# A change to a kernel

A Trainium2 kernel in Tile for eight cores. Each change is traced through the code before it is run; then its result is given, and at the end why.

## The inputs

From the reference program:

~~~python
D_MODEL = 2048
BATCH = 1
SEQ = 256
DEPTH = 1
CHUNK = 64
N_META = 16
D_MIX = D_MODEL
ATTN_WIDTH = D_MIX // 2
N_DIFF_HEADS = 8
DIFF_HEAD_DIM = ATTN_WIDTH // (2 * N_DIFF_HEADS)
V_HEAD_DIM = 2 * DIFF_HEAD_DIM
ROT_DIM = DIFF_HEAD_DIM // 4
ROPE_THETA = 500000.0
Q_BLOCK = 128
SSD_WIDTH = D_MIX - ATTN_WIDTH
SSD_HEAD_DIM = 64
N_SSD_HEADS = SSD_WIDTH // SSD_HEAD_DIM
N_SSD_GROUPS = 2
HEADS_PER_GROUP = N_SSD_HEADS // N_SSD_GROUPS
D_STATE = 128
CONV_WIDTH = 4
CONV_DIM = SSD_WIDTH + 2 * N_SSD_GROUPS * D_STATE
D_FF = 5632
EPS = 1e-6
IN_PROJ_DIM = 3 * ATTN_WIDTH + SSD_WIDTH + CONV_DIM + N_SSD_HEADS
kernel_name = "hymba_diffattn_ssd_macaron_block"
_first_inputs = setup_float32
~~~

The reference program's inputs, by name, type and shape, before any split over the cores:

~~~text
x: bfloat16 [1, 256, 2048]
meta_tokens: bfloat16 [16, 2048]
ffn1_norm: bfloat16 [1, 2048]
ffn1_w_gate: bfloat16 [1, 2048, 5632]
ffn1_w_up: bfloat16 [1, 2048, 5632]
ffn1_w_down: bfloat16 [1, 5632, 2048]
mix_norm: bfloat16 [1, 2048]
w_in: bfloat16 [1, 2048, 5648]
q_norm: bfloat16 [1, 64]
k_norm: bfloat16 [1, 64]
lambda_q1: bfloat16 [1, 64]
lambda_k1: bfloat16 [1, 64]
lambda_q2: bfloat16 [1, 64]
lambda_k2: bfloat16 [1, 64]
attn_out_norm: bfloat16 [1, 128]
conv_w: bfloat16 [1, 4, 1536]
conv_b: bfloat16 [1, 1536]
dt_bias: bfloat16 [1, 16]
a_log: bfloat16 [1, 16]
d_skip: bfloat16 [1, 16]
ssd_norm: bfloat16 [1, 1024]
w_out: bfloat16 [1, 2048, 2048]
ffn2_norm: bfloat16 [1, 2048]
ffn2_w_gate: bfloat16 [1, 2048, 5632]
ffn2_w_up: bfloat16 [1, 2048, 5632]
ffn2_w_down: bfloat16 [1, 5632, 2048]
~~~

## The kernel

This version passes the check below. Parts that the changes do not touch are left out, as marked.

~~~python
from contextlib import ExitStack
import numpy as np
import ml_dtypes
from concourse import mybir
import concourse.bass as bass
F32 = mybir.dt.float32
BF = mybir.dt.bfloat16
AF = mybir.ActivationFunctionType
OP = mybir.AluOpType
AX = mybir.AxisListType
RG = [list(range(8))]
T = 272
NM = 16
TS = (0, 16, 144)
OWN = ((0, 16), (16, 144), (144, 272))
FFC = 704
EPS = 1e-6
NEG = -1e30
def input_shard_spec():
    c = ("core_a", "core_b", "hbm")
    col = (None, None, c)
    return {
        "ffn1_w_gate": col, "ffn1_w_up": col, "ffn1_w_down": col,
        "ffn2_w_gate": col, "ffn2_w_up": col, "ffn2_w_down": col,
        "w_out": col,
    }
def _consts():
    bf = ml_dtypes.bfloat16
    ident = np.eye(128, dtype=np.float32)
    tri = np.triu(np.ones((128, 128), np.float32))
    ct = np.concatenate([tri, np.ones((128, 256), np.float32)], axis=1)
    negm = np.where(tri > 0, 0.0, NEG).astype(np.float32)
    blk = np.zeros((128, 128), np.float32)
    blk[:64, :64] = 1.0 / 64
    blk[64:, 64:] = 1.0 / 64
    perm = np.zeros((128, 128), np.float32)
    for b in (0, 64):
        for i in range(8):
            perm[b + 8 + i, b + i] = 1.0
            perm[b + i, b + 8 + i] = 1.0
    am = np.zeros((128, 64), np.float32)
    am[:64, :] = NEG
    big = np.concatenate([ident, ct, -negm, blk, perm, am], axis=1).astype(bf)
    inv = np.power(500000.0, -np.arange(0, 16, 2, dtype=np.float32) / 16)
    ang = np.arange(T, dtype=np.float32)[:, None] * inv[None, :]
    cos, sin = np.cos(ang).T, np.sin(ang).T
    C = np.ones((128, T), np.float32)
    S = np.zeros((128, T), np.float32)
    for b in (0, 64):
        C[b:b + 8] = cos
        C[b + 8:b + 16] = cos
        S[b:b + 8] = -sin
        S[b + 8:b + 16] = sin
    valid = np.ones((128, 8), np.float32)
    valid[16:, 0:2] = 0.0
    rope = np.concatenate([C, S, valid], axis=1).astype(np.float32)
    return big, rope
def kernel(tc, ins, outs):
    nc = tc.nc
    ET = mybir.EngineType
    with tc.manual_schedule(engines={ET.PE, ET.Activation, ET.Pool, ET.SP}):
        _body(tc, nc, ins, outs)
def _body(tc, nc, ins, outs):
    big_np, rope_np = _consts()
    big_d = nc.inline_tensor(big_np, name="cbig")
    rope_d = nc.inline_tensor(rope_np, name="crope")
    TT = nc.vector.tensor_tensor
    TSc = nc.vector.tensor_scalar
    STT = nc.vector.scalar_tensor_tensor
    mm = nc.tensor.matmul
    with tc.sbuf_pool(name="wp", bufs=3) as wp, tc.sbuf_pool(name="cp", bufs=1) as cp, \
            tc.psum_pool(name="pp", bufs=8) as pp:
        fstack, mstack = ExitStack(), ExitStack()
        fp = fstack.enter_context(tc.sbuf_pool(name="fp", bufs=1))
        def ps(dt=F32):
            return pp.tile([128, 512] if dt == F32 else [128, 1024], dt, tag="ps", name="ps")
        def sync_dep(inst, on):
            tc.add_manual_dep(inst.ins, on.ins.name, mybir.DependencyInfo(mybir.DependencyClass.Sync, mybir.DependencyReason.DATA),
                              reason="dma pacing")
        x = ins["x"][0]
        xv = x.rearrange("(a p) f -> p a f", p=128)
        win = cp.tile([128, 16, 7 * 128], BF, name="win")
        x_sb = win[:].rearrange("p k f -> p (k f)")[:, 0:4096].rearrange("p (a f) -> p a f", a=2)
        attall = cp.tile([128, 8, 256], BF, name="attall")
        ssdall = cp.tile([128, 8, 256], BF, name="ssdall")
        meta_sb = attall[0:16, :, :].rearrange("p r f -> p (r f)")
        junk = ssdall[:].rearrange("p r f -> p (r f)")
        big = cp.tile([128, big_np.shape[1]], BF, name="big")
        rows1 = cp.tile([16, 128], BF, name="rows1")
        meta2 = cp.tile([128, 256], BF, name="meta2")
        nc.scalar.dma_start(out=big[:, 0:128], in_=big_d[:, 0:128])
        nc.scalar.dma_start(out=rows1[:], in_=ins["ffn1_norm"][0].rearrange("(k f) -> k f", f=128))
        nc.scalar.dma_start(out=meta2[:], in_=ins["meta_tokens"].rearrange("t (g f) -> (t g) f", g=8))
        for hf in range(2):
            for a in range(2):
                nc.sync.dma_start(out=x_sb[:, a, hf * 1024:hf * 1024 + 1024], in_=xv[:, a, hf * 1024:hf * 1024 + 1024])
        ident = big[:, 0:128]
        ct = big[:, 128:512]
        posm = big[:, 512:640]
        blk = big[:, 640:768]
        perm = big[:, 768:896]
        am = big[:, 896:960]
        stream = []
        BUDGET = 3.7
        def wdma(out, in_, cost, after=None):
            d = nc.sync.dma_start(out=out, in_=in_)
            tot = cost
            for prev, c in reversed(stream):
                if tot + c > BUDGET:
                    sync_dep(d, prev)
                    break
                tot += c
            if after is not None:
                sync_dep(d, after)
            stream.append((d, cost))
        def wtile():
            return wp.tile([128, 16 * FFC], BF, tag="w", name="w")
        def gu_parts(names):
            tiles = [wtile() for _ in names]
            views = [t[:].rearrange("p (k f) -> p k f", k=16) for t in tiles]
            srcs = [ins[n][0].rearrange("(k p) f -> p k f", p=128) for n in names]
            return views, srcs
        def load_d(name, after=None):
            t = wtile()
            v = t[:].rearrange("p (k f) -> p k f", k=44)
            s = ins[name][0].rearrange("(r f) c -> r f c", r=8)
            for R in range(8):
                wdma(v[:, R * 5:R * 5 + 5, :], s[R, 0:640, :].rearrange("(j p) c -> p j c", p=128), 1.0, after if R == 0 else None)
            for h in range(2):
                wdma(v[h * 64:h * 64 + 64, 40:44, :], ins[name][0].rearrange("(s h f) c -> h f s c", h=2, s=4)[h, 640:704, :, :], 0.4)
            return v
        (g1, u1), gus = gu_parts(("ffn1_w_gate", "ffn1_w_up"))
        for lo, hi in ((0, 384), (384, 704)):
            for kg in range(0, 16, 4):
                for v, s in zip((g1, u1), gus):
                    wdma(v[:, kg:kg + 4, lo:hi], s[:, kg:kg + 4, lo:hi], 1.1)
        d1 = load_d("ffn1_w_down")
        rows = cp.tile([64, 128], BF, name="rows")
        nc.gpsimd.memset(rows[:], 0.0)
        pidg = nc.gpsimd.partition_id()
        grpg = pidg // 4
        nc.gpsimd.dma_start(out=meta_sb, in_=ins["meta_tokens"][:, :])
        nc.gpsimd.dma_start(out=big[:, 128:], in_=big_d[:, 128:])
        def row(i, n, src):
            nc.gpsimd.dma_start(out=rows[i:i + n, :], in_=src)
        cw = ins["conv_w"][0]
        cb = ins["conv_b"]
        xo = cp.tile([128, 2, 256], BF, name="xo")
        mo = cp.tile([16, 256], BF, name="mo")
        row(16, 2, ins["mix_norm"][0].rearrange("(k f) -> k f", f=128)[bass.ds(pidg * 2, 2), :])
        row(18, 2, ins["ffn2_norm"][0].rearrange("(k f) -> k f", f=128)[bass.ds(pidg * 2, 2), :])
        row(20, 1, ins["attn_out_norm"][:, :])
        row(21, 1, ins["ssd_norm"][:, bass.ds(pidg * 128, 128)])
        row(22, 4, cw[:, bass.ds(pidg * 128, 128)])
        row(26, 4, cw[:, bass.ds(grpg * 128 + 1024, 128)])
# ... lines 156 to 162 left out
        hv = cp.tile([128, 6], BF, name="hv")
# ... lines 164 to 166 left out
        lamv = cp.tile([128, 4, 64], BF, name="lamv")
# ... lines 168 to 171 left out
        onesb = cp.tile([128, 128], BF, name="onesb")
        nc.vector.memset(onesb[:], 1.0)
        onesf = cp.tile([128, 128], F32, name="onesf")
        nc.vector.memset(onesf[:], 1.0)
        epsc = cp.tile([128, 1], F32, name="epsc")
        nc.vector.memset(epsc[:], EPS)
        mhalf = cp.tile([128, 8], F32, name="mhalf")
        nc.vector.memset(mhalf[:], -0.5)
        warmt = cp.tile([128, 512], BF, name="warmt")
        nc.vector.memset(warmt[:], 0.0)
        def warm(n, cols=512):
            p = ps()
            for _ in range(n):
                mm(p[:, 0:cols], lhsT=onesb[:], rhs=warmt[:, 0:cols], start=True, stop=True)
        warm(8)
        ident32 = cp.tile([128, 128], F32, name="ident32")
# ... lines 188 to 191 left out
        wf1 = cp.tile([128, 16], F32, name="wf1")
        nc.vector.tensor_copy(out=wf1[:], in_=p[:, 0:16])
        xT = fp.tile([128, 16, T], BF, name="xT")
# ... lines 195 to 209 left out
        ss = cp.tile([128, 3], F32, name="ss")
# ... lines 211 to 214 left out
        def rstd_cols(ss_ap, n, width):
            v = cp.tile([128, 3], F32, tag="rs_v", name="rs_v", bufs=2)
            TSc(out=v[:, 0:n], in0=ss_ap, scalar1=1.0 / width, scalar2=EPS, op0=OP.mult, op1=OP.add)
            r = cp.tile([128, 3], F32, tag="rs_r", name="rs_r", bufs=2)
            nc.gpsimd.tensor_tensor(out=r[:, 0:n], in0=v[:, 0:n], in1=mhalf[:, 0:n], op=OP.pow)
            return r
        def bcast_rows(r, n, out_sb, owns):
            dg = cp.tile([128, 3, 128], F32, tag="dg", name="dg", bufs=2)
            TT(out=dg[:, 0:n, :], in0=ident32[:].unsqueeze(1).broadcast_to([128, n, 128]),
               in1=r[:, 0:n].unsqueeze(2).broadcast_to([128, n, 128]), op=OP.mult)
            p = ps()
            for i, (a, b) in enumerate(owns):
                mm(p[:, a:b], lhsT=onesf[:], rhs=dg[:, i, 0:b - a], start=True, stop=True)
            nc.vector.tensor_copy(out=out_sb, in_=p[:, 0:owns[-1][1]])
# ... lines 229 to 231 left out
        rope = cp.tile([128, rope_np.shape[1]], F32, name="rope")
        ctab, stab = rope[:, 0:T], rope[:, T:2 * T]
        valid = rope[:, 2 * T:2 * T + 6]
        wdt = cp.tile([128, 16, 2], BF, name="wdt")
        wv = ins["w_in"][0].rearrange("(r h p) f -> h p r f", p=128, h=2)
        winv = win[:].rearrange("p (r h) f -> p h r f", h=2)
        BX, BB, BC, BZ, BK, BQ, BV = range(7)
# ... lines 239 to 247 left out
        wout = cp.tile([128, 16, 256], BF, name="wout")
# ... lines 249 to 251 left out
        h0 = cp.tile([128, 2, T], F32, name="h0")
        colv = cp.tile([128, 64], F32, name="colv")
        def col(i):
            return colv[:, i:i + 1]
        dgc = cp.tile([128, 12, 128], BF, name="dgc")
        wpr = cp.tile([128, 2], F32, name="wpr")
        hvf = cp.tile([128, 6], F32, name="hvf")
        ls = cp.tile([128, 2], F32, name="ls")
        dsk = cp.tile([128, 1], F32, name="dsk")
        tabs = {BQ: cp.tile([128, 2, T], F32, name="tcsq"), BK: cp.tile([128, 2, T], F32, name="tcsk")}
        xr = {b: cp.tile([128, T + 3], BF, name="xr%d" % b) for b in (BX, BB, BC)}
        vtok = cp.tile([128, 3, 128], BF, name="vtok")
        xdt = cp.tile([128, 3, 2, 64], BF, name="xdt")
        def prep_pe():
            p = ps(BF)
            nc.tensor.transpose(p[:, 0:64], rows[:], ident[0:64, 0:64])
            nc.vector.tensor_copy(out=colv[:], in_=p[:, 0:64])
            p = ps(BF)
            pv = p[:, 0:2 * T].rearrange("p (a t) -> p a t", a=2)
            for i in range(2):
                sl = slice(i * 128, i * 128 + 128)
                nc.tensor.transpose(pv[:, i, 0:16], mo[:, sl], ident[0:16, 0:16])
                nc.tensor.transpose(pv[:, i, 16:144], xo[:, 0, sl], ident)
                nc.tensor.transpose(pv[:, i, 144:272], xo[:, 1, sl], ident)
            nc.vector.tensor_copy(out=h0[:], in_=pv)
            nc.vector.tensor_copy(out=wn[:], in_=colv[:, 37:39])
        wn = cp.tile([128, 2], BF, name="wn")
        aexp = cp.tile([128, 2], F32, name="aexp")
        sca = cp.tile([128, 4], F32, name="sca")
        def prep_pe2():
            p = ps()
            mm(p[:, 0:2], lhsT=perm, rhs=wn[:], start=True, stop=True)
            nc.vector.tensor_copy(out=wpr[:], in_=p[:, 0:2])
        def prep_lam():
            nc.vector.tensor_copy(out=hvf[:], in_=hv[:])
            lt = cp.tile([128, 2, 64], F32, name="lt")
            lv = lamv[:].rearrange("p (a b) d -> p a b d", b=2)
            TT(out=lt[:], in0=lv[:, :, 0, :], in1=lv[:, :, 1, :], op=OP.mult)
            nc.vector.tensor_reduce(out=ls[:], in_=lt[:], axis=AX.X, op=OP.add)
            nc.scalar.preload_act_table_set("natural_log_exp_and_others")
            nc.scalar.activation(out=aexp[:], in_=hvf[:, 2:4], func=AF.Exp)
            elam = cp.tile([128, 2], F32, name="elam")
            nc.scalar.activation(out=elam[:], in_=ls[:], func=AF.Exp)
            nlam = cp.tile([128, 1], F32, name="nlam")
            TT(out=nlam[:], in0=elam[:, 1:2], in1=elam[:, 0:1], op=OP.subtract)
            TSc(out=nlam[:], in0=nlam[:], scalar1=-0.2, scalar2=None, op0=OP.add)
            lab = cp.tile([128, 1], F32, name="lab")
            STT(out=lab[:], in0=nlam[:], scalar=-1.0, in1=nlam[:], op0=OP.mult, op1=OP.max)
            TSc(out=lab[:], in0=lab[:], scalar1=1.0, scalar2=None, op0=OP.max)
            nc.vector.reciprocal(out=sca[:, 0:1], in_=lab[:])
            TT(out=sca[:, 1:2], in0=sca[:, 0:1], in1=nlam[:], op=OP.mult)
            TSc(out=lab[:], in0=sca[:, 0:1], scalar1=sca[:, 0:1], scalar2=EPS, op0=OP.mult, op1=OP.mult)
            TSc(out=sca[:, 2:3], in0=lab[:], scalar1=1e-37, scalar2=None, op0=OP.max)
            TSc(out=lab[:], in0=sca[:, 0:1], scalar1=1.8446743e19, scalar2=None, op0=OP.mult)
            TT(out=sca[:, 3:4], in0=lab[:], in1=lab[:], op=OP.mult)
        def prep_rest():
            nc.vector.tensor_copy(out=dsk[0:64, :], in_=hvf[0:64, 4:5])
            nc.vector.tensor_copy(out=dsk[64:128, :], in_=hvf[64:128, 5:6])
            for i in range(12):
                TSc(out=dgc[:, i, :], in0=ident, scalar1=col(22 + i), scalar2=None, op0=OP.mult)
            for i, (b, sc) in enumerate(((BQ, 0.125), (BK, 1.0))):
                TSc(out=tabs[b][:, 0, :], in0=ctab, scalar1=col(37 + i), scalar2=sc, op0=OP.mult, op1=OP.mult)
                TSc(out=tabs[b][:, 1, :], in0=stab, scalar1=wpr[:, i:i + 1], scalar2=sc, op0=OP.mult, op1=OP.mult)
            for b in (BX, BB, BC):
                nc.vector.memset(xr[b][:, 0:3], 0.0)
            nc.vector.memset(vtok[:, 0, :], 0.0)
        def ffn_act(pg, pu, rbc, N, out, rows_=128):
            gs = cp.tile([128, T], F32, tag="gs", name="gs", bufs=2)
            us = cp.tile([128, T], F32, tag="us", name="us", bufs=2)
            sg = gs
            R = rows_
            TT(out=gs[0:R, 0:N], in0=pg, in1=rbc[0:R, :], op=OP.mult)
            nc.scalar.activation(out=sg[0:R, 0:N], in_=gs[0:R, 0:N], func=AF.Silu)
            TT(out=us[0:R, 0:N], in0=pu, in1=(rbc[64:128, :] if R == 64 else rbc), op=OP.mult)
            TT(out=out, in0=sg[0:R, 0:N], in1=us[0:R, 0:N], op=OP.mult)
        def bc(cc, sem, out, in_):
            return cc.remote_dma_broadcast_einops(out, in_, remote_sem=sem, repeat="R p f -> S p R f")
        def send_act(cc, j, N, act, aall, ahalf):
            if j < 5:
                bc(cc, cc.sems[j], aall[:, j, :, 0:N], act[:, j, 0:N])
            else:
                bc(cc, cc.sems[5], ahalf[0:64, 1:9, 0:N], act[0:64, 5, 0:N])
                bc(cc, cc.sems[6], ahalf[64:128, 0:8, 0:N], act[0:64, 5, 0:N])
        def wait_act(cc, N, aall, ahalf):
            for j in range(5):
                cc.wait_inc(cc.sems[j], 16, acquire=[aall[:, j, :, 0:N]])
            cc.wait_inc(cc.sems[5], 16, acquire=[ahalf[0:64, 1:9, 0:N]])
            cc.wait_inc(cc.sems[6], 16, acquire=[ahalf[64:128, 0:8, 0:N]])
        def kof(aall, ahalf):
            return [(R * 5 + j, aall[:, j, R, :]) for j in range(5) for R in range(8)] + \
                   [(40 + s, ahalf[:, 2 * s + 1, :]) for s in range(4)]
        hpay = [cp.tile([128, T], BF, name="hpay%d" % i) for i in range(2)]
        hall = [cp.tile([128, 8, T], BF, name="hall%d" % i) for i in range(2)]
        hst = cp.tile([1, T], F32, name="hst")
        hstall = cp.tile([8, T], F32, name="hstall")
        hsq = [cp.tile([128, T], BF, name="hsq%d" % i) for i in range(2)]
        def h_send(cc, sem, i, psum, half_w, base_w, scalar, base, h, N):
            last = STT(out=hpay[i][:, 0:N], in0=psum, scalar=half_w, in1=base_w, op0=OP.mult, op1=OP.add)
            bc(cc, sem, hall[i][:, :, 0:N], hpay[i][:, 0:N])
            STT(out=h, in0=psum, scalar=scalar, in1=base, op0=OP.mult, op1=OP.add)
            nc.scalar.activation(out=hsq[i][:, 0:N], in_=h, func=AF.Square)
            return last
        def st_send(cc, sem, sqs, N, st, stall):
            p = ps()
            for i, q in enumerate(sqs):
                mm(p[0:1, 0:N], lhsT=onesb[:, 0:1], rhs=q, start=(i == 0), stop=(i == len(sqs) - 1))
            nc.vector.tensor_copy(out=st[:, 0:N], in_=p[0:1, 0:N])
            cc.remote_dma_broadcast_einops(stall[:, 0:N], st[:, 0:N], remote_sem=sem, repeat="R p f -> S (R p) f")
        def st_rows(stall, N, width, out):
            p = ps()
            mm(p[:, 0:N], lhsT=onesf[0:8, :], rhs=stall[:, 0:N], start=True, stop=True)
            nc.scalar.activation(out=out, in_=p[:, 0:N], func=AF.Ln, scale=1.0 / width, bias=epsc[:])
            nc.scalar.activation(out=out, in_=out, func=AF.Exp, scale=-0.5)
            return p
        act = fp.tile([128, 6, T], BF, name="act")
        aall = fp.tile([128, 5, 8, T], BF, name="aall")
        ahalf = fp.tile([128, 9, T], BF, name="ahalf")
        sstall = cp.tile([8, 256], F32, name="sstall")
        sst = cp.tile([1, 256], F32, name="sst")
        wsc = cp.tile([128, 4], F32, name="wsc")
        h0w = cp.tile([128, 2, T], F32, name="h0w")
        rbc1 = cp.tile([128, T], F32, name="rbc1")
        h1 = cp.tile([128, 2, T], F32, name="h1")
        rbc2 = cp.tile([128, T], F32, name="rbc2")
        with tc.collective(replica_groups=RG, shared_outs=[aall[:], ahalf[:], hall[0][:], hall[1][:], hstall[:]], sems=10) as cc:
            pgu = [ps() for _ in range(6)]
            for kg in range(0, 16, 4):
                if kg == 12:
                    bcast_rows(r1, 3, rbc1[:], OWN)
                for j in range(3):
                    for i, w in enumerate((g1, u1)):
                        for k in range(kg, kg + 4):
                            mm(pgu[2 * j + i][:, 0:T], lhsT=w[:, k, j * 128:j * 128 + 128], rhs=xT[:, k, :],
                               start=(k == 0), stop=(k == 15))
            for j in range(3):
                ffn_act(pgu[2 * j][:, 0:T], pgu[2 * j + 1][:, 0:T], rbc1[:], T, act[:, j, :])
                send_act(cc, j, T, act, aall, ahalf)
            for j in range(3, 5):
                pg, pu = ps(), ps()
                for q, w in ((pg, g1), (pu, u1)):
                    for k in range(16):
                        mm(q[:, 0:T], lhsT=w[:, k, j * 128:j * 128 + 128], rhs=xT[:, k, :], start=(k == 0), stop=(k == 15))
                ffn_act(pg[:, 0:T], pu[:, 0:T], rbc1[:], T, act[:, j, :])
                send_act(cc, j, T, act, aall, ahalf)
                (prep_pe if j == 3 else prep_pe2)()
            pg = ps()
            for k in range(16):
                mm(pg[0:64, 0:T], lhsT=g1[:, k, 640:704], rhs=xT[:, k, :], start=(k == 0), stop=(k == 15))
                mm(pg[64:128, 0:T], lhsT=u1[:, k, 640:704], rhs=xT[:, k, :], start=(k == 0), stop=(k == 15))
            ffn_act(pg[0:64, 0:T], pg[64:128, 0:T], rbc1[:], T, act[0:64, 5, :], rows_=64)
            send_act(cc, 5, T, act, aall, ahalf)
            prep_lam()
            TSc(out=wsc[:, 0:2], in0=colv[:, 16:18], scalar1=0.5, scalar2=None, op0=OP.mult)
            for i in range(2):
                TSc(out=h0w[:, i, :], in0=h0[:, i, :], scalar1=col(16 + i), scalar2=None, op0=OP.mult)
            wait_act(cc, T, aall, ahalf)
            (g2, u2), gus = gu_parts(("ffn2_w_gate", "ffn2_w_up"))
            for half in range(2):
                for rg in range(0, 8, 2):
                    for v, s in zip((g2, u2), gus):
                        vv = v.rearrange("p (r h) f -> p h r f", h=2)
                        sv = s.rearrange("p (r h) f -> p h r f", h=2)
                        wdma(vv[:, half, rg:rg + 2, :], sv[:, half, rg:rg + 2, :], 1.1)
            kord = kof(aall, ahalf)
            for ot in range(2):
                pd = ps()
                for n, (wi, a) in enumerate(kord):
                    mm(pd[:, 0:T], lhsT=d1[:, wi, ot * 128:ot * 128 + 128], rhs=a, start=(n == 0), stop=(n == 43))
                h_send(cc, cc.sems[7 + ot], ot, pd[:, 0:T], wsc[:, ot:ot + 1], h0w[:, ot, :], 0.5, h0[:, ot, :], h1[:, ot, :], T)
                cc.wait_inc(cc.sems[7 + ot], 16, acquire=[hall[ot][:]])
            prep_rest()
            fstack.close()
            mp = mstack.enter_context(tc.sbuf_pool(name="mp", bufs=1, reuse_waits="tile"))
            tp = mp
            c0 = {b: (16 if b in (BQ, BZ) else 0) for b in range(7)}
            pin, pofs = {}, {}
            for b in (BX, BB, BC, BZ, BK, BV):
                pin[b], pofs[b] = ps(), 0
            pin[BQ], pofs[BQ] = pin[BZ], 256
            wid = {b: T - c0[b] for b in range(7)}
            def pv_(b):
                return pin[b][:, pofs[b]:pofs[b] + wid[b]]
            def w_blk(half, b):
                for R in range(8):
                    mm(pv_(b), lhsT=win[:, 2 * R + half, b * 128:b * 128 + 128], rhs=hall[half][:, R, c0[b]:T],
                       start=(half == 0 and R == 0 and b != BQ), stop=(half == 1 and R == 7), skip_group_check=(b in (BQ, BZ)))
            for b in (BX, BB, BC, BZ, BK, BQ, BV):
                w_blk(0, b)
                if b == BC:
                    st_send(cc, cc.sems[9], [q[:] for q in hsq], T, hst, hstall)
                    cc.wait_inc(cc.sems[9], 16, acquire=[hstall[:]])
        xc = {}
        with tc.collective(replica_groups=RG, shared_outs=[attall[:], ssdall[:], sstall[:]], sems=3) as cc:
            w_blk(1, BX)
            w_blk(1, BB)
            w_blk(1, BC)
            prow = st_rows(hstall, T, 2048, rbc2[:])
            for b in (BX, BB, BC):
                TT(out=xr[b][:, 3:], in0=pv_(b), in1=rbc2[:], op=OP.mult)
            pdt = ps()
            for c in range(3):
                for half in range(2):
                    for R in range(8):
                        mm(pdt[:, 2 * c:2 * c + 2], lhsT=hall[half][:, R, TS[c]:TS[c] + 128], rhs=wdt[:, 2 * R + half, :],
                           start=(half == 0 and R == 0), stop=(half == 1 and R == 7))
            w_blk(1, BZ)
            zs = tp.tile([128, 256], F32, name="zs")
            TT(out=zs[:], in0=pv_(BZ), in1=rbc2[:, 16:T], op=OP.mult)
            for c in range(3):
                mm(prow[:, 300 + c:301 + c], lhsT=rbc2[0:1, TS[c]:TS[c] + 128], rhs=onesf[0:1, 0:1], start=True, stop=True)
            rcol = tp.tile([128, 3], F32, name="rcol")
            nc.vector.tensor_copy(out=rcol[:], in_=prow[:, 300:303])
            dtr = tp.tile([128, 3, 2], F32, name="dtr")
# ... lines 465 to 467 left out
            dta = tp.tile([128, 6], F32, name="dta")
            STT(out=dta[:], in0=dtf, scalar=-1.0, in1=dtf, op0=OP.mult, op1=OP.max)
            dte = tp.tile([128, 6], F32, name="dte")
            nc.scalar.activation(out=dte[:], in_=dta[:], func=AF.Exp, scale=-1.0)
            dtl = tp.tile([128, 6], F32, name="dtl")
            nc.scalar.activation(out=dtl[:], in_=dte[:], func=AF.Ln, bias=1.0)
            nc.scalar.preload_act_table_set("silu_and_others")
            dtt = tp.tile([128, 6], F32, name="dtt")
            STT(out=dtt[:], in0=dtf, scalar=0.0, in1=dtl[:], op0=OP.max, op1=OP.add)
            dtm = tp.tile([128, 3, 2], F32, name="dtm")
            TT(out=dtm[:].rearrange("p a b -> p (a b)"), in0=dtt[:], in1=valid, op=OP.mult)
            da = tp.tile([128, 3, 2], F32, name="da")
            TT(out=da[:], in0=dtm[:], in1=aexp[:].unsqueeze(1).broadcast_to([128, 3, 2]), op=OP.mult)
            dhl = tp.tile([128, 2, 6], BF, name="dhl")
# ... lines 482 to 484 left out
            for i, b in enumerate((BX, BB, BC)):
# ... lines 486 to 488 left out
                xc[b] = tp.tile([128, T], BF, name="xc%d" % b)
                nc.scalar.activation(out=xc[b][:], in_=p[:, 0:T], func=AF.Silu, bias=col(34 + i))
            zg = tp.tile([128, 256], BF, name="zg")
# ... lines 492 to 501 left out
            acol = tp.tile([128, 6], F32, name="acol")
# ... lines 503 to 519 left out
            for b in (BK, BQ):
                a0 = c0[b]
                qs[b] = tp.tile([128, T], F32, name="qs%d" % b)
                TT(out=qs[b][:, a0:T], in0=pv_(b), in1=rbc2[:, a0:T], op=OP.mult)
                qb[b] = tp.tile([128, T], BF, name="qb%d" % b)
                nc.gpsimd.tensor_copy(out=qb[b][:, a0:T], in_=qs[b][:, a0:T])
                sq[b] = tp.tile([128, T], BF, name="sq%d" % b)
                nc.scalar.activation(out=sq[b][:, a0:T], in_=qs[b][:, a0:T], func=AF.Square)
                t1[b] = tp.tile([128, T], F32, name="t1%d" % b)
# ... lines 529 to 531 left out
            gt = tp.tile([128, 640], BF, name="gt")
# ... lines 533 to 547 left out
            vs = tp.tile([128, T], BF, name="vs")
# ... lines 549 to 554 left out
            mt = [tp.tile([128, 640], BF, name="mt%d" % h) for h in range(2)]
            dec = [tp.tile([128, 640], BF, name="dec%d" % h) for h in range(2)]
            def decays(h):
                for c, src, dst, w in ((0, 0, 0, 256), (1, 256, 256, 128), (1, 128, 384, 128), (2, 384, 512, 128)):
                    nc.scalar.activation(out=dec[h][:, dst:dst + w], in_=parow[h][:, src:src + w], func=AF.Exp, scale=-1.0,
                                         bias=acol[:, 2 * c + h:2 * c + h + 1])
                TT(out=mt[h][:], in0=dec[h][:], in1=gt[:], op=OP.mult)
            def norm_rope(b):
                a0 = c0[b]
                rq[b] = tp.tile([128, T], F32, name="rq%d" % b)
                nc.scalar.activation(out=rq[b][:, a0:T], in_=p1[b][:, a0:T], func=AF.Ln, bias=epsc[:])
                nc.scalar.activation(out=rq[b][:, a0:T], in_=rq[b][:, a0:T], func=AF.Exp, scale=-0.5)
                t2 = tp.tile([128, T], F32, tag="t2", name="t2", bufs=2)
                TT(out=t2[:, a0:T], in0=p2[b][:, a0:T], in1=tabs[b][:, 1, a0:T], op=OP.mult)
                TT(out=t1[b][:, a0:T], in0=t1[b][:, a0:T], in1=t2[:, a0:T], op=OP.add)
                qk[b] = tp.tile([128, T], BF, name="qk%d" % b)
                TT(out=qk[b][:, a0:T], in0=t1[b][:, a0:T], in1=rq[b][:, a0:T], op=OP.mult)
# ... lines 572 to 581 left out
            wT = tp.tile([128, 3, 256], BF, name="wT")
            wat, scs = {}, {}
            for qt in range(2):
                nk = 144 if qt == 0 else 272
                sc = [ps(), ps()]
                for s in range(2):
                    mm(sc[s][:, 0:nk], lhsT=qk[BQ][s * 64:s * 64 + 64, TS[qt + 1]:TS[qt + 1] + 128],
                       rhs=qk[BK][s * 64:s * 64 + 64, 0:nk], start=True, stop=False)
                for s in range(2):
                    mm(sc[s][:, nk - 64:nk], lhsT=ident, rhs=am, start=False, stop=True)
                scs[qt] = sc
            py = ps()
            offs_ = ((0, 0, 256), (256, 0, 256), (512, 128, 256))
            for h in range(2):
                for c, (o, a, b) in enumerate(offs_):
                    mm(py[h * 64:h * 64 + 64, a:b], lhsT=xdt[:, c, h, :], rhs=mt[h][:, o:o + b - a], start=(c == 0), stop=(c == 2),
                       skip_group_check=True)
            for qt in range(2):
                nk = 144 if qt == 0 else 272
                E, sm = [], []
                for s in range(2):
                    sc = scs[qt]
                    m = tp.tile([128, 1], F32, tag="mx", name="mx", bufs=4)
                    nc.vector.tensor_reduce(out=m[:], in_=sc[s][:, 0:nk], axis=AX.X, op=OP.max, negate=True)
                    e = tp.tile([128, T], F32, tag="E", name="E", bufs=4)
                    z = tp.tile([128, 1], F32, tag="sm", name="sm", bufs=4)
                    nc.scalar.activation(out=e[:, 0:nk], in_=sc[s][:, 0:nk], func=AF.Exp, bias=m[:], accum_out=z[:])
                    E.append(e)
                    sm.append(z)
                l = tp.tile([128, 2], F32, tag="l", name="l", bufs=2)
                for s in range(2):
                    nc.vector.reciprocal(out=l[:, s:s + 1], in_=sm[s][:])
                TT(out=l[:], in0=l[:], in1=sca[:, 0:2], op=OP.mult)
                e1 = E[1]
                TSc(out=e1[:, 0:nk], in0=E[1][:, 0:nk], scalar1=l[:, 1:2], scalar2=None, op0=OP.mult)
                w = tp.tile([128, T], BF, tag="wat", name="wat", bufs=2)
                STT(out=w[:, 0:nk], in0=E[0][:, 0:nk], scalar=l[:, 0:1], in1=e1[:, 0:nk], op0=OP.mult, op1=OP.add)
                wat[qt] = w
            yg = tp.tile([128, 256], F32, name="yg")
            STT(out=yg[:], in0=xc[BX][:, 16:T], scalar=dsk[:], in1=py[:, 0:256], op0=OP.mult, op1=OP.add)
            TT(out=yg[:], in0=yg[:], in1=zg[:], op=OP.mult)
            ssp = tp.tile([128, 256], BF, name="ssp")
            nc.scalar.activation(out=ssp[:], in_=yg[:], func=AF.Copy, scale=col(21))
            bc(cc, cc.sems[0], ssdall[:], ssp[:])
            ysq = tp.tile([128, 256], BF, name="ysq")
            nc.scalar.activation(out=ysq[:], in_=yg[:], func=AF.Square)
            os_ = tp.tile([128, 2], F32, name="os")
            ob = tp.tile([128, 2, 128], BF, name="ob")
            oj = tp.tile([128, 128], F32, name="oj")
            for qt in range(2):
                p = ps(BF)
                pv = p[:, 0:384].rearrange("p (a t) -> p a t", a=3)
                nkt = 2 + qt
                for c in range(nkt):
                    nc.tensor.transpose(pv[:, c, :], wat[qt][:, TS[c]:TS[c] + 128], ident)
                nc.vector.tensor_copy(out=wT[:, 0:nkt, qt * 128:qt * 128 + 128], in_=pv[:, 0:nkt, :])
                if qt == 0:
                    st_send(cc, cc.sems[1], [ysq[:]], 256, sst, sstall)
                po = ps()
# ... lines 641 to 644 left out
            ov = tp.tile([128, 2], F32, name="ov")
            TSc(out=ov[:], in0=os_[:], scalar1=1.0 / 128, scalar2=sca[:, 2:3], op0=OP.mult, op1=OP.add)
            orr = tp.tile([128, 2], F32, name="orr")
            nc.gpsimd.tensor_tensor(out=orr[:], in0=ov[:], in1=mhalf[:, 0:2], op=OP.pow)
            gk = tp.tile([128, 2], F32, name="gk")
            TSc(out=gk[:], in0=os_[:], scalar1=sca[:, 3:4], scalar2=None, op0=OP.is_le)
            atp = tp.tile([128, 256], BF, name="atp")
            pt = ps()
            for qt in range(2):
                dgo = tp.tile([128, 128], BF, tag="dgo", name="dgo", bufs=2)
# ... lines 655 to 657 left out
            bc(cc, cc.sems[2], attall[:], atp[:])
            cc.wait_inc(cc.sems[0], 16, acquire=[ssdall[:]])
            cc.wait_inc(cc.sems[1], 16, acquire=[sstall[:]])
            cc.wait_inc(cc.sems[2], 16, acquire=[attall[:]])
        rbc3 = cp.tile([128, 256], F32, name="rbc3")
        rbc4 = cp.tile([128, 256], F32, name="rbc4")
        psd = [ps(), ps()]
        pat = [ps(), ps()]
        h2 = cp.tile([128, 2, 256], F32, name="h2")
        pb = [ps() for _ in range(4)]
        def acc(j, i):
            n = 2 * j + i
            return pb[n // 2][:, (n % 2) * 256:(n % 2) * 256 + 256]
        def gu_pass(half, j):
            for i, w in enumerate((g2, u2)):
                for R in range(8):
                    k = 2 * R + half
                    mm(acc(j, i), lhsT=w[:, k, j * 128:j * 128 + 128], rhs=hall[half][:, R, 0:256],
                       start=(half == 0 and R == 0 and i == 0), stop=(half == 1 and R == 7 and i == 1), skip_group_check=True)
        def gu_half(half):
            for R in range(8):
                k = 2 * R + half
                for i, w in enumerate((g2, u2)):
                    mm(pb[5][i * 64:i * 64 + 64, 0:256], lhsT=w[:, k, 640:704], rhs=hall[half][:, R, 0:256],
                       start=(half == 0 and R == 0), stop=(half == 1 and R == 7))
        with tc.collective(replica_groups=RG, shared_outs=[hall[0][:], hall[1][:], hstall[:]], sems=3) as cc:
# ... lines 684 to 687 left out
            tr = mp.tile([128, 2, 256], F32, name="tr")
            trw = mp.tile([128, 2, 256], F32, name="trw")
# ... lines 690 to 693 left out
            for ot in range(2):
                for R in range(8):
                    mm(pat[ot][:, 0:256], lhsT=wout[:, R, ot * 128:ot * 128 + 128], rhs=attall[:, R, :], start=(R == 0), stop=(R == 7))
                sent = h_send(cc, cc.sems[ot], ot, pat[ot][:, 0:256], col(18 + ot), trw[:, ot, :], 1.0, tr[:, ot, :], h2[:, ot, :], 256)
                cc.wait_inc(cc.sems[ot], 16, acquire=[hall[ot][:, :, 0:256]])
            d2 = load_d("ffn2_w_down", after=sent)
            mstack.close()
            f2 = fstack.enter_context(tc.sbuf_pool(name="f2", bufs=1, reuse_waits="tile"))
            act = f2.tile([128, 6, T], BF, name="act2")
            aall = f2.tile([128, 5, 8, T], BF, name="aall2")
            ahalf = f2.tile([128, 9, T], BF, name="ahalf2")
            fino = f2.tile([128, 2, 256], BF, name="fino")
            fin = f2.tile([128, 2, 8, 256], BF, name="fin")
# ... lines 707 to 709 left out
            st_send(cc, cc.sems[2], [q[:, 0:256] for q in hsq], 256, hst, hstall)
            cc.wait_inc(cc.sems[2], 16, acquire=[hstall[:, 0:256]])
            for j in range(2, 5):
                gu_pass(0, j)
# ... lines 714 to 716 left out
        with tc.collective(replica_groups=RG, shared_outs=[aall[:], ahalf[:], fin[:]], sems=9) as cc:
# ... lines 718 to 720 left out
            for j in range(5):
                gu_pass(1, j)
                ffn_act(acc(j, 0), acc(j, 1), rbc4[:], 256, act[:, j, 0:256])
                send_act(cc, j, 256, act, aall, ahalf)
            wait_act(cc, 256, aall, ahalf)
            h2t = f2.tile([128, 2, 256], F32, name="h2t")
            for a in range(2):
# ... lines 728 to 734 left out
            for a in range(2):
# ... lines 736 to 739 left out
                bc(cc, cc.sems[7 + a], fin[:, a, :, :], fino[:, a, :])
                cc.wait_inc(cc.sems[7 + a], 16, acquire=[fin[:, a, :, :]])
                nc.sync.dma_start(out=outv[:, a, :], in_=fin[:, a, :, :].rearrange("p r f -> p (r f)"))
        fstack.close()
~~~

## The check

Each version is built for the chip and then run in the instruction-level simulator with its race detector on. The run must end, and the outputs must be finite and agree with the reference within bounds. A version can fail by a data race, a semaphore race, a deadlock, NaN or inf, wrong values, a read of memory that it has not written, or a refusal by the build. The simulator fills memory that was never written with NaN and refuses most reads of bytes that still belong to an earlier tile. Tile gives a tile its slot at its first write; tiles of one tag take their slots in the order in which the code first writes them, while other ready work may be reordered; a deadlock over slots is found when the kernel is built.

## Change 1, to the kernel above

~~~diff
--- before.py
+++ after.py
@@ -20,7 +20,7 @@
     c = ("core_a", "core_b", "hbm")
     col = (None, None, c)
     return {
-        "ffn1_w_gate": col, "ffn1_w_up": col, "ffn1_w_down": col,
+        "ffn1_w_gate": col, "ffn1_w_up": col, "ffn1_w_down": (None, c, None),
         "ffn2_w_gate": col, "ffn2_w_up": col, "ffn2_w_down": col,
         "w_out": col,
     }
@@ -58,7 +58,7 @@
 def kernel(tc, ins, outs):
     nc = tc.nc
     ET = mybir.EngineType
-    with tc.manual_schedule(engines={ET.PE, ET.Activation, ET.Pool, ET.SP}):
+    with tc.manual_schedule(engines={ET.PE, ET.Activation, ET.Pool, ET.SP, ET.DVE}):
         _body(tc, nc, ins, outs)
 def _body(tc, nc, ins, outs):
     big_np, rope_np = _consts()
@@ -101,7 +101,7 @@
         perm = big[:, 768:896]
         am = big[:, 896:960]
         stream = []
-        BUDGET = 3.7
+        BUDGET = 3.1
         def wdma(out, in_, cost, after=None):
             d = nc.sync.dma_start(out=out, in_=in_)
             tot = cost
@@ -134,7 +134,15 @@
             for kg in range(0, 16, 4):
                 for v, s in zip((g1, u1), gus):
                     wdma(v[:, kg:kg + 4, lo:hi], s[:, kg:kg + 4, lo:hi], 1.1)
-        d1 = load_d("ffn1_w_down")
+        d1 = wtile()
+        d1v = d1[:, 0:10240].rearrange("p (j f) -> p j f", j=5)
+        d1h = d1[:, 10240:11264]
+        dsrc = ins["ffn1_w_down"][0]
+        for j in range(5):
+            for hf in range(2):
+                wdma(d1v[:, j, hf * 1024:hf * 1024 + 1024], dsrc[j * 128:j * 128 + 128, hf * 1024:hf * 1024 + 1024], 0.75)
+        for hf in range(2):
+            wdma(d1h[hf * 64:hf * 64 + 64, :], dsrc[640:704, hf * 1024:hf * 1024 + 1024], 0.4)
         rows = cp.tile([64, 128], BF, name="rows")
         nc.gpsimd.memset(rows[:], 0.0)
         pidg = nc.gpsimd.partition_id()
@@ -283,7 +291,6 @@
             mm(p[:, 0:2], lhsT=perm, rhs=wn[:], start=True, stop=True)
             nc.vector.tensor_copy(out=wpr[:], in_=p[:, 0:2])
         def prep_lam():
-            nc.vector.tensor_copy(out=hvf[:], in_=hv[:])
             lt = cp.tile([128, 2, 64], F32, name="lt")
             lv = lamv[:].rearrange("p (a b) d -> p a b d", b=2)
             TT(out=lt[:], in0=lv[:, :, 0, :], in1=lv[:, :, 1, :], op=OP.mult)
@@ -305,17 +312,19 @@
             TSc(out=lab[:], in0=sca[:, 0:1], scalar1=1.8446743e19, scalar2=None, op0=OP.mult)
             TT(out=sca[:, 3:4], in0=lab[:], in1=lab[:], op=OP.mult)
         def prep_rest():
+            nc.vector.tensor_copy(out=hvf[:], in_=hv[:])
             nc.vector.tensor_copy(out=dsk[0:64, :], in_=hvf[0:64, 4:5])
             nc.vector.tensor_copy(out=dsk[64:128, :], in_=hvf[64:128, 5:6])
             for i in range(12):
                 TSc(out=dgc[:, i, :], in0=ident, scalar1=col(22 + i), scalar2=None, op0=OP.mult)
+            for b in (BX, BB, BC):
+                nc.vector.memset(xr[b][:, 0:3], 0.0)
+            nc.vector.memset(vtok[:, 0, :], 0.0)
+        def prep_tabs():
             for i, (b, sc) in enumerate(((BQ, 0.125), (BK, 1.0))):
                 TSc(out=tabs[b][:, 0, :], in0=ctab, scalar1=col(37 + i), scalar2=sc, op0=OP.mult, op1=OP.mult)
                 TSc(out=tabs[b][:, 1, :], in0=stab, scalar1=wpr[:, i:i + 1], scalar2=sc, op0=OP.mult, op1=OP.mult)
-            for b in (BX, BB, BC):
-                nc.vector.memset(xr[b][:, 0:3], 0.0)
-            nc.vector.memset(vtok[:, 0, :], 0.0)
-        def ffn_act(pg, pu, rbc, N, out, rows_=128):
+        def ffn_act(pg, pu, rbc, N, out, rows_=128, out2=None):
             gs = cp.tile([128, T], F32, tag="gs", name="gs", bufs=2)
             us = cp.tile([128, T], F32, tag="us", name="us", bufs=2)
             sg = gs
@@ -324,6 +333,8 @@
             nc.scalar.activation(out=sg[0:R, 0:N], in_=gs[0:R, 0:N], func=AF.Silu)
             TT(out=us[0:R, 0:N], in0=pu, in1=(rbc[64:128, :] if R == 64 else rbc), op=OP.mult)
             TT(out=out, in0=sg[0:R, 0:N], in1=us[0:R, 0:N], op=OP.mult)
+            if out2 is not None:
+                TT(out=out2, in0=sg[0:R, 0:N], in1=us[0:R, 0:N], op=OP.mult)
         def bc(cc, sem, out, in_):
             return cc.remote_dma_broadcast_einops(out, in_, remote_sem=sem, repeat="R p f -> S p R f")
         def send_act(cc, j, N, act, aall, ahalf):
@@ -364,8 +375,8 @@
             nc.scalar.activation(out=out, in_=out, func=AF.Exp, scale=-0.5)
             return p
         act = fp.tile([128, 6, T], BF, name="act")
-        aall = fp.tile([128, 5, 8, T], BF, name="aall")
-        ahalf = fp.tile([128, 9, T], BF, name="ahalf")
+        part = [fp.tile([128, 8, T], BF, name="part%d" % i) for i in range(2)]
+        parr = [fp.tile([128, 8, T], BF, name="parr%d" % i) for i in range(2)]
         sstall = cp.tile([8, 256], F32, name="sstall")
         sst = cp.tile([1, 256], F32, name="sst")
         wsc = cp.tile([128, 4], F32, name="wsc")
@@ -373,7 +384,7 @@
         rbc1 = cp.tile([128, T], F32, name="rbc1")
         h1 = cp.tile([128, 2, T], F32, name="h1")
         rbc2 = cp.tile([128, T], F32, name="rbc2")
-        with tc.collective(replica_groups=RG, shared_outs=[aall[:], ahalf[:], hall[0][:], hall[1][:], hstall[:]], sems=10) as cc:
+        with tc.collective(replica_groups=RG, shared_outs=[parr[0][:], parr[1][:], hall[0][:], hall[1][:], hstall[:]], sems=5) as cc:
             pgu = [ps() for _ in range(6)]
             for kg in range(0, 16, 4):
                 if kg == 12:
@@ -385,26 +396,22 @@
                                start=(k == 0), stop=(k == 15))
             for j in range(3):
                 ffn_act(pgu[2 * j][:, 0:T], pgu[2 * j + 1][:, 0:T], rbc1[:], T, act[:, j, :])
-                send_act(cc, j, T, act, aall, ahalf)
             for j in range(3, 5):
                 pg, pu = ps(), ps()
                 for q, w in ((pg, g1), (pu, u1)):
                     for k in range(16):
                         mm(q[:, 0:T], lhsT=w[:, k, j * 128:j * 128 + 128], rhs=xT[:, k, :], start=(k == 0), stop=(k == 15))
                 ffn_act(pg[:, 0:T], pu[:, 0:T], rbc1[:], T, act[:, j, :])
-                send_act(cc, j, T, act, aall, ahalf)
-                (prep_pe if j == 3 else prep_pe2)()
+                if j == 3:
+                    prep_pe()
+                    prep_rest()
+                else:
+                    prep_pe2()
             pg = ps()
             for k in range(16):
                 mm(pg[0:64, 0:T], lhsT=g1[:, k, 640:704], rhs=xT[:, k, :], start=(k == 0), stop=(k == 15))
                 mm(pg[64:128, 0:T], lhsT=u1[:, k, 640:704], rhs=xT[:, k, :], start=(k == 0), stop=(k == 15))
-            ffn_act(pg[0:64, 0:T], pg[64:128, 0:T], rbc1[:], T, act[0:64, 5, :], rows_=64)
-            send_act(cc, 5, T, act, aall, ahalf)
-            prep_lam()
-            TSc(out=wsc[:, 0:2], in0=colv[:, 16:18], scalar1=0.5, scalar2=None, op0=OP.mult)
-            for i in range(2):
-                TSc(out=h0w[:, i, :], in0=h0[:, i, :], scalar1=col(16 + i), scalar2=None, op0=OP.mult)
-            wait_act(cc, T, aall, ahalf)
+            ffn_act(pg[0:64, 0:T], pg[64:128, 0:T], rbc1[:], T, act[0:64, 5, :], rows_=64, out2=act[64:128, 5, :])
             (g2, u2), gus = gu_parts(("ffn2_w_gate", "ffn2_w_up"))
             for half in range(2):
                 for rg in range(0, 8, 2):
@@ -412,14 +419,44 @@
                         vv = v.rearrange("p (r h) f -> p h r f", h=2)
                         sv = s.rearrange("p (r h) f -> p h r f", h=2)
                         wdma(vv[:, half, rg:rg + 2, :], sv[:, half, rg:rg + 2, :], 1.1)
-            kord = kof(aall, ahalf)
-            for ot in range(2):
+            def main(t):
+                p = ps()
+                for j in range(5):
+                    mm(p[:, 0:T], lhsT=d1v[:, j, t * 128:t * 128 + 128], rhs=act[:, j, :], start=(j == 0), stop=False)
+                return p
+            def tails(t, pair):
+                for i in range(2):
+                    mm(pair[i][:, 0:T], lhsT=d1h[i * 64:i * 64 + 64, t * 128:t * 128 + 128], rhs=act[i * 64:i * 64 + 64, 5, :],
+                       start=False, stop=True)
+                ch, d = t % 2, t // 2
+                nc.vector.tensor_copy(out=part[ch][:, d, :], in_=pair[0][:, 0:T])
+                nc.scalar.activation(out=part[ch][:, d + 4, :], in_=pair[1][:, 0:T], func=AF.Copy)
+            def a2a(ch):
+                cc.remote_dma_broadcast_einops(parr[ch][:], part[ch][:], remote_sem=cc.sems[ch], rearrange="R p S f -> S p R f")
+                cc.wait_inc(cc.sems[ch], 16, acquire=[parr[ch][:]])
+            def total(ch):
                 pd = ps()
-                for n, (wi, a) in enumerate(kord):
-                    mm(pd[:, 0:T], lhsT=d1[:, wi, ot * 128:ot * 128 + 128], rhs=a, start=(n == 0), stop=(n == 43))
-                h_send(cc, cc.sems[7 + ot], ot, pd[:, 0:T], wsc[:, ot:ot + 1], h0w[:, ot, :], 0.5, h0[:, ot, :], h1[:, ot, :], T)
-                cc.wait_inc(cc.sems[7 + ot], 16, acquire=[hall[ot][:]])
-            prep_rest()
+                for R in range(8):
+                    mm(pd[:, 0:T], lhsT=ident, rhs=parr[ch][:, R, :], start=(R == 0), stop=(R == 7))
+                h_send(cc, cc.sems[2 + ch], ch, pd[:, 0:T], wsc[:, ch:ch + 1], h0w[:, ch, :], 0.5, h0[:, ch, :], h1[:, ch, :], T)
+                cc.wait_inc(cc.sems[2 + ch], 16, acquire=[hall[ch][:]])
+            first = [main(0), main(8)]
+            second = [main(2), main(10)]
+            tails(0, first)
+            tails(2, second)
+            prep_lam()
+            TSc(out=wsc[:, 0:2], in0=colv[:, 16:18], scalar1=0.5, scalar2=None, op0=OP.mult)
+            for i in range(2):
+                TSc(out=h0w[:, i, :], in0=h0[:, i, :], scalar1=col(16 + i), scalar2=None, op0=OP.mult)
+            for t in (4, 6):
+                tails(t, [main(t), main(t + 8)])
+            a2a(0)
+            for t in (1, 3, 5):
+                tails(t, [main(t), main(t + 8)])
+            total(0)
+            tails(7, [main(7), main(15)])
+            a2a(1)
+            prep_tabs()
             fstack.close()
             mp = mstack.enter_context(tc.sbuf_pool(name="mp", bufs=1, reuse_waits="tile"))
             tp = mp
@@ -436,10 +473,12 @@
                     mm(pv_(b), lhsT=win[:, 2 * R + half, b * 128:b * 128 + 128], rhs=hall[half][:, R, c0[b]:T],
                        start=(half == 0 and R == 0 and b != BQ), stop=(half == 1 and R == 7), skip_group_check=(b in (BQ, BZ)))
             for b in (BX, BB, BC, BZ, BK, BQ, BV):
+                if b == BB:
+                    total(1)
                 w_blk(0, b)
-                if b == BC:
-                    st_send(cc, cc.sems[9], [q[:] for q in hsq], T, hst, hstall)
-                    cc.wait_inc(cc.sems[9], 16, acquire=[hstall[:]])
+                if b == BK:
+                    st_send(cc, cc.sems[4], [q[:] for q in hsq], T, hst, hstall)
+                    cc.wait_inc(cc.sems[4], 16, acquire=[hstall[:]])
         xc = {}
         with tc.collective(replica_groups=RG, shared_outs=[attall[:], ssdall[:], sstall[:]], sems=3) as cc:
             w_blk(1, BX)
@@ -596,29 +635,30 @@
                 for c, (o, a, b) in enumerate(offs_):
                     mm(py[h * 64:h * 64 + 64, a:b], lhsT=xdt[:, c, h, :], rhs=mt[h][:, o:o + b - a], start=(c == 0), stop=(c == 2),
                        skip_group_check=True)
+            mx, E, sm = {}, {}, {}
             for qt in range(2):
                 nk = 144 if qt == 0 else 272
-                E, sm = [], []
                 for s in range(2):
-                    sc = scs[qt]
-                    m = tp.tile([128, 1], F32, tag="mx", name="mx", bufs=4)
-                    nc.vector.tensor_reduce(out=m[:], in_=sc[s][:, 0:nk], axis=AX.X, op=OP.max, negate=True)
-                    e = tp.tile([128, T], F32, tag="E", name="E", bufs=4)
-                    z = tp.tile([128, 1], F32, tag="sm", name="sm", bufs=4)
-                    nc.scalar.activation(out=e[:, 0:nk], in_=sc[s][:, 0:nk], func=AF.Exp, bias=m[:], accum_out=z[:])
-                    E.append(e)
-                    sm.append(z)
+                    mx[qt, s] = tp.tile([128, 1], F32, name="mx%d%d" % (qt, s))
+                    nc.vector.tensor_reduce(out=mx[qt, s][:], in_=scs[qt][s][:, 0:nk], axis=AX.X, op=OP.max, negate=True)
+                    E[qt, s] = tp.tile([128, T], F32, name="E%d%d" % (qt, s))
+                    sm[qt, s] = tp.tile([128, 1], F32, name="sm%d%d" % (qt, s))
+                    nc.scalar.activation(out=E[qt, s][:, 0:nk], in_=scs[qt][s][:, 0:nk], func=AF.Exp, bias=mx[qt, s][:],
+                                         accum_out=sm[qt, s][:])
+            def weights(qt):
+                nk = 144 if qt == 0 else 272
                 l = tp.tile([128, 2], F32, tag="l", name="l", bufs=2)
                 for s in range(2):
-                    nc.vector.reciprocal(out=l[:, s:s + 1], in_=sm[s][:])
+                    nc.vector.reciprocal(out=l[:, s:s + 1], in_=sm[qt, s][:])
                 TT(out=l[:], in0=l[:], in1=sca[:, 0:2], op=OP.mult)
-                e1 = E[1]
-                TSc(out=e1[:, 0:nk], in0=E[1][:, 0:nk], scalar1=l[:, 1:2], scalar2=None, op0=OP.mult)
+                TSc(out=E[qt, 1][:, 0:nk], in0=E[qt, 1][:, 0:nk], scalar1=l[:, 1:2], scalar2=None, op0=OP.mult)
                 w = tp.tile([128, T], BF, tag="wat", name="wat", bufs=2)
-                STT(out=w[:, 0:nk], in0=E[0][:, 0:nk], scalar=l[:, 0:1], in1=e1[:, 0:nk], op0=OP.mult, op1=OP.add)
+                STT(out=w[:, 0:nk], in0=E[qt, 0][:, 0:nk], scalar=l[:, 0:1], in1=E[qt, 1][:, 0:nk], op0=OP.mult, op1=OP.add)
                 wat[qt] = w
+            weights(0)
             yg = tp.tile([128, 256], F32, name="yg")
             STT(out=yg[:], in0=xc[BX][:, 16:T], scalar=dsk[:], in1=py[:, 0:256], op0=OP.mult, op1=OP.add)
+            weights(1)
             TT(out=yg[:], in0=yg[:], in1=zg[:], op=OP.mult)
             ssp = tp.tile([128, 256], BF, name="ssp")
             nc.scalar.activation(out=ssp[:], in_=yg[:], func=AF.Copy, scale=col(21))
~~~

### Trace

1. Hunks in order.
   - `ffn1_w_down` is sharded on its middle axis.
   - DVE joins the manual schedule.
   - `BUDGET` becomes 3.1.
   - `d1` becomes one `w` tile with views `d1v` and `d1h`.
   - The `hvf` copy moves from `prep_lam` to `prep_rest`, and `prep_tabs` is split off.
   - `ffn_act` gains `out2`.
   - `part`/`parr` replace `aall`/`ahalf` in `fp`, and the first collective has 5 semaphores.
   - `send_act`/`wait_act` leave it; `main`, `tails`, `a2a`, `total` enter.
   - `total(1)` goes into the `w_blk` loop, and the statistics move from BC to BK.
   - The softmax is split into maxima/exponentials and `weights`.

2. Down weight shape. The new shard is 704 rows by 2048 columns per core. `d1v` takes columns 0 to 10240 as 5 x 2048, and `d1h` takes 10240 to 11264, so the last column is 16*704 = 11264, which is the tile width. For j = 0 the source rows are 0..127, for j = 4 they are 512..639, and the tail rows are 640..703. Nothing runs over. The largest cost, 1.1, stays below 3.1, so pacing still finds an earlier DMA each time.

3. Tail mapping. `d1h` partitions 0..63 hold output columns 0..1023, and 64..127 hold 1024..2047. `tails(0, ...)` uses columns 0..127 of each half, which are blocks 0 and 8; t = 3 gives blocks 3 and 11; t = 7 gives 7 and 15. The pairs are `main(t)` and `main(t+8)`. Block b belongs to core b//2, half b%2. For t = 3, ch = 1 and d = 1: block 3 is core 1 half 1, block 11 is core 5 half 1, and `d + 4` is 5. The indices agree.

4. Are partitions 64..127 of `act[:, 5, :]` written before the second tail reads them? `out2=act[64:128, 5, :]` writes them. Both inputs, `sg[0:64]` and `us[0:64]`, start at partition 0, so the two-SBUF-input hazard does not arise. Only the output is shifted, as `us` already is from `pg[64:128]`. The tail's operands both start at 64*i.

5. Accumulation groups. `main` starts at j = 0 with `stop=False`; the tail has `start=False, stop=True`. Each group has its own bank, so no other start clears its bits. The two row tiles of a tail go to different banks, `pair[0]` and `pair[1]`, so the row-tile collision named by the Trainium skill's PSUM page is not met. DVE reads one bank and ACT the other.

6. PSUM slots there. `first` and `second` hold four tiles, and `tails(0)`, `tails(2)` read them before `main(4)` is first written. Two tiles then live per trip. `total(0)` adds one, read by `h_send`. Eight are never exceeded.

7. PSUM slots in the `w_blk` loop. The first-write order is BX, the `pd` of `total(1)`, BB, BC, BZ, BK, the statistics tile, BV. `pd` ends at `h_send`, and the statistics tile at its copy. Then six `pin` tiles remain, plus `prow` and `pdt`: eight. The next tile follows the `xr` products that read BX, BB and BC.

8. DVE in program order. Could a DVE operation precede one that PE needs? `prep_rest` runs after `prep_pe` wrote `colv`; it waits on `hv`, which is a load set before. `prep_lam` reads `hvf[:, 2:4]` later. `prep_tabs` reads `wpr` from `prep_pe2`, and `colv`. `h0w` and `wsc` precede `total(0)`. In the printed lines each DVE operand has its producer earlier in the code. Slot pressure in the left-out attention lines cannot be counted.

9. The exchange. `rearrange="R p S f -> S p R f"` sends slice S of `part` to slice R of `parr` on core S. `part[0]` is full after t = 0, 2, 4, 6, then `a2a(0)`; `part[1]` is full after t = 1, 3, 5, 7, then `a2a(1)`. Each of eight sources lands one slice per receiver, and the wait is 16 as for the broadcasts. The sems are 0 and 1 for exchanges, 2 and 3 for `hall`, 4 for statistics: five, each met once. The Trainium skill does not say how this call counts, so the 16 rests on the same eight-sender pattern.

10. Sum. `total(ch)` adds eight bf16 slices through `ident` into fp32 PSUM. Eight bf16 roundings of partials are about the size of the bf16 roundings already in `act` and `hpay`; the values should hold. The output dtype is fp32, so no low-precision accumulation is involved.

11. Pool lifetime. `fstack.close()` stands before the loop, and `if b == BB: total(1)` reads `parr[1]`, a tile of `fp`, after that line. Does anything take the bytes first? The pool `mp` opens with `reuse_waits="tile"`, and its first printed tile is `zs`, written in the next collective. That write reads `rbc2`, which comes through `st_rows` from `hstall`, from `st_send` over `hsq[1]`, from `h_send` in `total(1)`, from the matmuls on `parr[1]`. So the overwrite is ordered after the read by data alone. A tile release depends on all accessors of the tile. Whether the builder objects to an access after the close is not visible; this stays the open risk.

12. Statistics. `hsq[1]` is written in `total(1)` at BB, and `st_send` runs after BK, so both squares exist. `w_blk(0, ...)` reads only `hall[0]`, acquired in `total(0)`. `w_blk(1, ...)` reads `hall[1]`, acquired by `cc.wait_inc(cc.sems[2 + ch], ...)` in `total(1)`.

13. ACT tables. `prep_lam` now follows the Silu of the tail block and two ACT copies. Copy and Square after it are filler functions, in every set by the Trainium skill's ScalarE page. The later Ln and Exp are in the preloaded set.

14. Softmax split. `E`, `mx` and `sm` have four distinct names each, in place of four slots per tag, so the space is equal. `weights(0)` and `weights(1)` read `sm[qt, s]` and `E[qt, s]` written above. `wat[1]` is set before the transposes. The four score banks are read before new tiles need them.

15. Space and wp slots. `fp` gives up 21760 + 4896 = 26656 bytes and takes 4 x 4352 = 17408. `g2` and `u2` follow the last reads of `g1` and `u1`, and `d2` takes the slot of `d1` after `tails(7)`.

16. Weighing. No certain fault appears. The riskiest new access is the read of `parr[1]` after `fstack.close()`; the chain through `rbc2` to `zs` orders any overwrite behind it, while a builder objection remains possible. Next is a slot cycle in unseen lines under the fixed DVE order. The forecast is a pass, with a refusal by the build as the main alternative.

Verdict before the run: it passes the check (chance of passing: 62 in 100).

### Result

The version passed the check.

## Why change 1 passed

A near version read memory that it had not written, or went out of bounds:

~~~text
concourse.bass_interp.WorkerFailure: Worker process crashed during simulation: 1 (exit code 1), 2 (exit code 1), 3 (exit code 1), 4 (exit code 1), 5 (exit code 1), 6 (exit code 1), 7 (exit code 1), 8 (exit code 1)
Worker 1 raised RuntimeError: Attempt to read data for sbuf tensor hvf_323 (id: 38) accessed memory that's uninitialized
(The other workers' errors are in this exception's `raised`, and on stderr.)
~~~

From that version to this one:

~~~diff
--- before.py
+++ after.py
@@ -292,5 +292,4 @@
             nc.vector.tensor_copy(out=wpr[:], in_=p[:, 0:2])
         def prep_lam():
-            nc.vector.tensor_copy(out=hvf[:], in_=hv[:])
             lt = cp.tile([128, 2, 64], F32, name="lt")
             lv = lamv[:].rearrange("p (a b) d -> p a b d", b=2)
@@ -314,4 +313,5 @@
             TT(out=sca[:, 3:4], in0=lab[:], in1=lab[:], op=OP.mult)
         def prep_rest():
+            nc.vector.tensor_copy(out=hvf[:], in_=hv[:])
             nc.vector.tensor_copy(out=dsk[0:64, :], in_=hvf[0:64, 4:5])
             nc.vector.tensor_copy(out=dsk[64:128, :], in_=hvf[64:128, 5:6])
~~~

The place most easily broken is the moved conversion `nc.vector.tensor_copy(out=hvf[:], in_=hv[:])`. The change calls `prep_rest()` inside the j == 3 arm, well before `prep_lam()`, and `prep_rest` reads `hvf[0:64, 4:5]` and `hvf[64:128, 5:6]` in its next two copies. With the copy as the first line of `prep_rest`, `hvf` is written before those reads, and `prep_lam` still finds it for `hvf[:, 2:4]`.

The near version leaves the copy in `prep_lam`. There `prep_rest` reads `hvf` first in code order, so no earlier write exists to depend on, and the simulator stops with "accessed memory that's uninitialized" on `hvf_323`. The message names the tensor, not the reader; the two `dsk` copies are likely, being its first readers. In the starting kernel `prep_lam()` was called before `prep_rest()`, which protected the same reads.

The deciding rule comes from code and message: a read's data dependency can only point to a write traced earlier. Elsewhere, `total(1)` reads `parr[1]` after `fstack.close()`; the run shows this builds and runs clean. The `parr` reads wait because `cc.wait_inc(cc.sems[ch], 16, acquire=[parr[ch][:]])` makes later readers wait, and eight senders adding 2 each give 16.

On a chip. No chip run of this version is shown, and a pass in the simulator leaves that open.

The trace in hindsight. The forecast was right. Step 8 decided it: `prep_rest` now makes `hvf`, and `prep_lam` reads it later. It did not spell out the two `dsk` reads that come first.

Step 7's count stands: BQ shares BZ's bank, so BX, BB, BC, BZ, BK and BV are six `pin` tiles, and `prow` and `pdt` make eight. Step 13 claims too much: the ScalarE page names relu, copy, identity and abs as fillers of every set, but not Square. In step 2, "each time" leaves out the first two paced loads, which have no earlier cost that takes the sum over 3.1.

The result settles the doubts of steps 8 and 11 for build and simulator: no slot deadlock, no refusal of `parr[1]` after the close. Step 8 left the attention lines uncounted; step 9 took 16 from the pattern, and the settled rule of 2 per sender confirms it.

To carry over. When a helper's call is moved earlier, list every tile it reads and check that each is written before that read in code order, especially tiles converted inside another helper.
